# Splitting the large SBUF work tag in two: a 16-slot tag for the residual tiles, shared in the feed-forward phase with hidden tiles, weight sums and the first down-projection loads

A Trainium2 kernel in Tile, reviewed for correctness before it was run.

## The reference

~~~python
import jax, jax.numpy as jnp
from jax import lax
import numpy as np
D_MODEL = 1024
BATCH = 1
SEQ = 1024
DEPTH = 2
N_MIXERS = 2
HG_HEADS = 8
HG_DK = D_MODEL // HG_HEADS
HG_DV = D_MODEL // HG_HEADS
HG_KDIM = HG_HEADS * HG_DK
HG_VDIM = HG_HEADS * HG_DV
HG_CHUNK = 64
N_HGRN = (DEPTH + 1) // 2
LRU_WIDTH = D_MODEL
LRU_BLOCKS = 4
LRU_BW = LRU_WIDTH // LRU_BLOCKS
CONV_WIDTH = 4
LRU_C = 8.0
N_LRU = DEPTH // 2
D_FF = ((8 * D_MODEL // 3 + 255) // 256) * 256
EPS = 1e-6
kernel_name = "hgrn2_rglru_interleaved_trunk"
def rmsnorm(x, w):
    xf = x.astype(jnp.float32)
    y = xf * lax.rsqrt(jnp.mean(xf * xf, axis=-1, keepdims=True) + EPS) * w.astype(jnp.float32)
    return y.astype(x.dtype)
def hgrn2_mixer(h, w_in, lb, norm_w, w_out):
    B, S, _ = h.shape
    C = HG_CHUNK
    nc = S // C
    proj = h @ w_in
    q, fl, v, g = jnp.split(proj, [HG_KDIM, 2 * HG_KDIM, 2 * HG_KDIM + HG_VDIM], axis=-1)
    q = jax.nn.silu(q.astype(jnp.float32))
    fl = fl.astype(jnp.float32)
    lbv = lb.astype(jnp.float32)
    log_f = jnp.logaddexp(jnp.log(lbv), jnp.log1p(-lbv) + jax.nn.log_sigmoid(fl))
    k = (1.0 - lbv) * jax.nn.sigmoid(-fl)
    def to_chunks(t, d):
        return t.reshape(B, nc, C, HG_HEADS, d).transpose(1, 0, 3, 2, 4)
    qc = to_chunks(q, HG_DK)
    kc = to_chunks(k, HG_DK)
    vc = to_chunks(v.astype(jnp.float32), HG_DV)
    bc = jnp.cumsum(to_chunks(log_f, HG_DK), axis=3)
    causal = jnp.tril(jnp.ones((C, C), dtype=bool))[:, :, None]
    def step(state, inp):
        qb, kb, vb, bb = inp
        rel = bb[:, :, :, None, :] - bb[:, :, None, :, :]
        decay = jnp.exp(jnp.where(causal, rel, -jnp.inf))
        scores = jnp.einsum('bhtk,bhtsk,bhsk->bhts', qb, decay, kb)
        o = jnp.einsum('bhts,bhsv->bhtv', scores, vb) + jnp.einsum('bhtk,bhkv->bhtv', qb * jnp.exp(bb), state)
        b_last = bb[:, :, -1, :]
        state = jnp.exp(b_last)[..., None] * state + jnp.einsum(
            'bhsk,bhsv->bhkv', kb * jnp.exp(b_last[:, :, None, :] - bb), vb)
        return state, o
    s0 = jnp.zeros((B, HG_HEADS, HG_DK, HG_DV), jnp.float32)
    _, oc = lax.scan(step, s0, (qc, kc, vc, bc))
    o = oc.transpose(1, 0, 3, 2, 4).reshape(B, S, HG_HEADS, HG_DV)
    o = o * lax.rsqrt(jnp.mean(o * o, axis=-1, keepdims=True) + EPS) * norm_w.astype(jnp.float32)
    o = o.reshape(B, S, HG_VDIM) * jax.nn.silu(g.astype(jnp.float32))
    return o.astype(h.dtype) @ w_out
def rglru_mixer(h, w_in, conv_w, conv_b, wa, ba, wx, bx, lam, w_out):
    B, S, _ = h.shape
    proj = h @ w_in
    y, u = jnp.split(proj, [LRU_WIDTH], axis=-1)
    y = jax.nn.gelu(y.astype(jnp.float32))
    u = u.astype(jnp.float32)
    u_pad = jnp.pad(u, ((0, 0), (CONV_WIDTH - 1, 0), (0, 0)))
    cw = conv_w.astype(jnp.float32)
    uc = conv_b.astype(jnp.float32)
    for tap in range(CONV_WIDTH):
        uc = uc + u_pad[:, tap:tap + S, :] * cw[tap]
    ub = uc.reshape(B, S, LRU_BLOCKS, LRU_BW)
    r = jax.nn.sigmoid(jnp.einsum('bsnc,ncd->bsnd', ub, wa.astype(jnp.float32)).reshape(B, S, LRU_WIDTH)
                       + ba.astype(jnp.float32))
    ig = jax.nn.sigmoid(jnp.einsum('bsnc,ncd->bsnd', ub, wx.astype(jnp.float32)).reshape(B, S, LRU_WIDTH)
                        + bx.astype(jnp.float32))
    log_a = -LRU_C * r * jax.nn.softplus(-lam.astype(jnp.float32))
    a = jnp.exp(log_a)
    b_in = jnp.sqrt(-jnp.expm1(2.0 * log_a)) * (ig * uc)
    def combine(left, right):
        a1, b1 = left
        a2, b2 = right
        return a1 * a2, a2 * b1 + b2
    _, hs = lax.associative_scan(combine, (a, b_in), axis=1)
    return (hs * y).astype(h.dtype) @ w_out
def swiglu(h, w_in, w_out):
    gate, up = jnp.split(h @ w_in, [D_FF], axis=-1)
    return (jax.nn.silu(gate) * up) @ w_out
def setup_inputs(seed: int = 0) -> dict:
    key = jax.random.key(seed)
    ks = jax.random.split(key, 24)
    f32 = jnp.float32
    D = D_MODEL
    def nrm(k, shape, fan_in):
        return jax.random.normal(k, shape, f32) * (fan_in ** -0.5)
    x = jax.random.normal(ks[0], (BATCH, SEQ, D), f32)
    norm_mix = 1.0 + 0.02 * jax.random.normal(ks[1], (DEPTH, D), f32)
    norm_ffn = 1.0 + 0.02 * jax.random.normal(ks[2], (DEPTH, D), f32)
    norm_final = 1.0 + 0.02 * jax.random.normal(ks[3], (D,), f32)
    hgrn_w_in = nrm(ks[4], (N_HGRN, D, 2 * HG_KDIM + 2 * HG_VDIM), D)
    hgrn_lb = 0.1 * jax.random.normal(ks[5], (N_HGRN + 1, HG_KDIM), f32)
    hgrn_norm = 1.0 + 0.02 * jax.random.normal(ks[6], (N_HGRN, HG_DV), f32)
    hgrn_w_out = nrm(ks[7], (N_HGRN, HG_VDIM, D), HG_VDIM)
    lru_w_in = nrm(ks[8], (N_LRU, D, 2 * LRU_WIDTH), D)
    lru_conv_w = nrm(ks[9], (N_LRU, CONV_WIDTH, LRU_WIDTH), CONV_WIDTH)
    lru_conv_b = 0.01 * jax.random.normal(ks[10], (N_LRU, LRU_WIDTH), f32)
    lru_wa = nrm(ks[11], (N_LRU, LRU_BLOCKS, LRU_BW, LRU_BW), LRU_BW)
    lru_ba = 0.01 * jax.random.normal(ks[12], (N_LRU, LRU_WIDTH), f32)
    lru_wx = nrm(ks[13], (N_LRU, LRU_BLOCKS, LRU_BW, LRU_BW), LRU_BW)
    lru_bx = 0.01 * jax.random.normal(ks[14], (N_LRU, LRU_WIDTH), f32)
    a0 = jax.random.uniform(ks[15], (N_LRU, LRU_WIDTH), f32, 0.9, 0.999)
    s = a0 ** (1.0 / LRU_C)
    lru_lambda = jnp.log(s) - jnp.log1p(-s)
    lru_w_out = nrm(ks[16], (N_LRU, LRU_WIDTH, D), LRU_WIDTH)
    ffn_w_in = nrm(ks[17], (DEPTH, D, 2 * D_FF), D)
    ffn_w_out = nrm(ks[18], (DEPTH, D_FF, D), D_FF)
    return {"x": x, "norm_mix": norm_mix, "norm_ffn": norm_ffn, "norm_final": norm_final,
            "hgrn_w_in": hgrn_w_in, "hgrn_lb": hgrn_lb, "hgrn_norm": hgrn_norm, "hgrn_w_out": hgrn_w_out,
            "lru_w_in": lru_w_in, "lru_conv_w": lru_conv_w, "lru_conv_b": lru_conv_b,
            "lru_wa": lru_wa, "lru_ba": lru_ba, "lru_wx": lru_wx, "lru_bx": lru_bx,
            "lru_lambda": lru_lambda, "lru_w_out": lru_w_out,
            "ffn_w_in": ffn_w_in, "ffn_w_out": ffn_w_out}
def reference(x, norm_mix, norm_ffn, norm_final, hgrn_w_in, hgrn_lb, hgrn_norm, hgrn_w_out,
              lru_w_in, lru_conv_w, lru_conv_b, lru_wa, lru_ba, lru_wx, lru_bx, lru_lambda, lru_w_out,
              ffn_w_in, ffn_w_out):
    lb_all = jnp.cumsum(jax.nn.softmax(hgrn_lb.astype(jnp.float32), axis=0), axis=0)
    for l in range(DEPTH):
        j = l // N_MIXERS
        hn = rmsnorm(x, norm_mix[l])
        if l % N_MIXERS == 0:
            mix = hgrn2_mixer(hn, hgrn_w_in[j], lb_all[j], hgrn_norm[j], hgrn_w_out[j])
        else:
            mix = rglru_mixer(hn, lru_w_in[j], lru_conv_w[j], lru_conv_b[j], lru_wa[j], lru_ba[j],
                              lru_wx[j], lru_bx[j], lru_lambda[j], lru_w_out[j])
        x = x + mix
        x = x + swiglu(rmsnorm(x, norm_ffn[l]), ffn_w_in[l], ffn_w_out[l])
    return rmsnorm(x, norm_final)
_drawn_inputs = setup_inputs
def setup_inputs(seed=0):
    import zlib
    import numpy as np
    out = dict(_drawn_inputs(seed))
    spreads = {}
    factors = {'norm_ffn': 2.933,
     'norm_final': 27.164,
     'hgrn_lb': 6.736,
     'hgrn_norm': 4.136,
     'lru_ba': 200.0,
     'lru_bx': 64.0,
     'lru_conv_b': 8.0,
     'lru_wa': 3.044}
    for name, (base, spread) in spreads.items():
        noise = np.random.default_rng([zlib.crc32(name.encode()), seed]).standard_normal(out[name].shape)
        drawn = base * np.exp(spread * noise) if base else spread * noise
        out[name] = __import__('jax').numpy.asarray(drawn.astype(out[name].dtype))
    for name, factor in factors.items():
        out[name] = (out[name] * factor).astype(out[name].dtype)
    return out
~~~

## The kernel before

This version passed the check below.

Parts that the change does not touch are left out, as marked.

~~~python
import math
from contextlib import ExitStack
import concourse.bass as bass
import concourse.tile as tile
from concourse import mybir
from concourse.masks import make_identity
from concourse._compat import with_exitstack
F32 = mybir.dt.float32
F32R = mybir.dt.float32r
I32 = mybir.dt.int32
U8 = mybir.dt.uint8
AF = mybir.ActivationFunctionType
ALU = mybir.AluOpType
P = 128
H = 512
EPS = 1e-6
GELU_C = 0.7978845608028654
N_ST, N_OUT = 7000.0, 1500.0
BLO = "010"
DELAY = {
    "n10": (7000.0, 3000.0),
    "n11": (6400.0, 2500.0),
# ... lines 23 to 27 left out
TAILS = (1, 3)
GRP = 4
LASTO = ((0, 0), None, (1, 0), None, (0, 1), (1, 1))
G_PL = 5500.0
LATE = 1
LASTC = 2
N_F, N_G = 2000.0, 2000.0
XC = 8, 0
Q1, Q2, Q3, Q4 = 4000.0, 600.0, 9000.0, 4
W_AT = (4, 6)
AHEAD = 3
NBT = 1
BT = ("F", "slab")
WL = "01000"
G_LV, G_PK, G_PU, G_PO, LAG = 1300.0, 1000.0, 1500.0, 5500.0, 1000.0
@with_exitstack
def tile_trunk(
    ctx: ExitStack,
    tc: tile.TileContext,
    x: bass.AP,
    norm_mix: bass.AP,
    norm_ffn: bass.AP,
    norm_final: bass.AP,
    hgrn_w_in: bass.AP,
    hgrn_lb: bass.AP,
    hgrn_norm: bass.AP,
    hgrn_w_out: bass.AP,
    lru_w_in: bass.AP,
    lru_conv_w: bass.AP,
    lru_conv_b: bass.AP,
    lru_wa: bass.AP,
    lru_ba: bass.AP,
    lru_wx: bass.AP,
    lru_bx: bass.AP,
    lru_lambda: bass.AP,
    lru_w_out: bass.AP,
    ffn_w_in: bass.AP,
    ffn_w_out: bass.AP,
    out: bass.AP,
):
    nc = tc.nc
    _, S, D = x.shape
    KT = D // P
    NHALF = S // H
    CPH = H // P
    DFF = ffn_w_out.shape[1]
    NH = hgrn_w_in.shape[2] // (4 * P)
    NB = lru_wa.shape[1]
    cp = ctx.enter_context(tc.tile_pool(name="const", bufs=1))
    sp = ctx.enter_context(tc.tile_pool(name="work", bufs=2))
    ps = ctx.enter_context(tc.tile_pool(name="psum", bufs=8, space=bass.MemoryType.PSUM))
    dp = ctx.enter_context(tc.tile_pool(name="spill", bufs=1, space=bass.MemoryType.DRAM))
    keep = tc.keep_in_program_order
    fix = [True]
    def ordered(f):
        def g(*args, **kwargs):
            ins = f(*args, **kwargs)
            return keep(ins) if fix[0] else ins
        return g
    tt = ordered(nc.vector.tensor_tensor)
    ts = ordered(nc.vector.tensor_scalar)
    stt = ordered(nc.vector.scalar_tensor_tensor)
    vcopy = ordered(nc.vector.tensor_copy)
    act = ordered(nc.scalar.activation)
    dma = ordered(nc.sync.dma_start)
    mm = nc.tensor.matmul
    BUFS = {"slab": 73, "raw": 6, "whi": 6, "wlo": 6, "F": 1}
    def t2k(tag, name, dtype=F32):
        return sp.tile([P, H], dtype, tag=tag, name=name, bufs=BUFS.get(tag, 2))
    def slab(name, dtype=F32):
        return t2k("slab", name, dtype)
    def psb(name):
        return ps.tile([P, H], F32, tag="p", name=name, bufs=8)
    def pe(ins):
        return keep(ins)
    ident = cp.tile([P, P], F32, name="ident")
    make_identity(nc, ident[:])
    ones = cp.tile([P, P], F32, name="ones")
    nc.vector.memset(ones[:], 1.0)
    identi = cp.tile([P, P], U8, name="identi")
    nc.vector.tensor_copy(identi[:], ident[:])
    masks = {}
    def make_mask(m):
        mf = t2k("D", f"mf{m}")[:, :P]
        keep(nc.gpsimd.memset(mf, 0.0))
        v = mf.rearrange("p (b h m) -> p b h m", h=2, m=m)[:, :, 1, :]
        keep(nc.gpsimd.memset(v, 1.0))
        nb = P // (2 * m)
        keep(
            nc.gpsimd.affine_select(
                out=v, in_=v, pattern=[[-2 * m, nb], [0, m]], compare_op=ALU.is_ge, fill=0.0, base=0, channel_multiplier=1
            )
        )
        keep(
            nc.gpsimd.affine_select(
                out=v, in_=v, pattern=[[2 * m, nb], [0, m]], compare_op=ALU.is_ge, fill=0.0, base=m - 1, channel_multiplier=-1
            )
        )
        mi = cp.tile([P, P], U8, name=f"mask{m}")
        keep(nc.gpsimd.tensor_copy(mi[:], mf))
        masks[m] = mi
    xT = {}
    xd = {(d, half): dp.tile([P, H], F32, name=f"xd{d}_{half}") for half in range(NHALF) for d in range(KT)}
    def half_of(d, half):
        if (d, half) not in xT:
            xT[d, half] = slab(f"xT{d}_{half}")
        return xT[d, half][:]
    def put_away(d, half):
        nc.sync.dma_start(xd[d, half][:], half_of(d, half))
        del xT[d, half]
    def bring_back(ds, half):
        for d in ds:
            keep(nc.sync.dma_start(half_of(d, half), xd[d, half][:]))
    xr, sq0 = {}, {}
    def load_x(half, d):
        xr[half, d] = slab(f"xr{half}_{d}")
        dma(
            xr[half, d][:].rearrange("p (c f) -> p c f", f=P),
            x[0, half * H : (half + 1) * H, d * P : (d + 1) * P].rearrange("(c p) f -> p c f", p=P),
        )
    def turn_x(half, d):
        pt = psb(f"ptx{half}_{d}")
        for i in range(CPH):
            pe(nc.tensor.transpose(pt[:, i * P : (i + 1) * P], xr[half, d][:, i * P : (i + 1) * P], ident[:]))
        return pt
    def square_x(half, d):
        sq = t2k("A" if d else "u", f"sqx{half}_{d}")
        act(sq[:], xr[half, d][:], AF.Square)
        if d:
            keep(nc.gpsimd.tensor_tensor(sq0[half][:], sq0[half][:], sq[:], ALU.add))
        else:
            sq0[half] = sq
    def factors_x(half):
        st = sp.tile([P, CPH], F32, tag="st0", name=f"st0_{half}")
        sq = sq0[half][:].rearrange("p (c f) -> p c f", f=P)
        keep(nc.vector.tensor_reduce(st[:], sq, mybir.AxisListType.X, ALU.add))
        rs = cp.tile([P, CPH], F32, name=f"rsx{half}")
        vcopy(rs[:], rsqrt(f"n0{half}", st[:], 1.0 / D, CPH))
        return rs[:]
    def split(name, src, tag="slab", lo_engine=None, kept=False):
        hi = t2k({"slab": "slab", "w": "whi"}[tag], f"hi_{name}", F32R)
        lo = t2k({"slab": "slab", "w": "wlo"}[tag], f"lo_{name}", F32R)
        act(hi[:], src, AF.Copy)
        ins = (lo_engine.tensor_tensor if lo_engine else tt)(lo[:], src, hi[:], ALU.subtract)
        if kept:
            keep(ins)
        return hi, lo
    def halves(name, src, lo_engine=None):
        hi, lo = slab(f"hi_{name}", F32R), slab(f"lo_{name}", F32R)
        act(hi[:], src, AF.Copy)
        sub = (lo_engine or nc.vector).tensor_tensor
        return (hi, lo), lambda: keep(sub(lo[:], src, hi[:], ALU.subtract))
    def load(name, src):
        raw = t2k("raw", f"raw_{name}")
        w = raw[:]
        if len(src.shape) == 3:
            w = w.rearrange("p (k f) -> p k f", k=src.shape[1])
        dma(w, src)
        return raw[:]
    def w_cols(name, w, c0, tag="w", lo_engine=None):
        src = w[:, c0 : c0 + P].rearrange("(k p) f -> p k f", p=P)
        raws = [load(f"{name}_{j}", src[:, 4 * j : 4 * j + 4, :]) for j in range(KT // 4)]
        res = []
        for j, raw in enumerate(raws):
            hi, lo = split(f"{name}_{j}", raw, tag, lo_engine)
            res += [(hi[:, k * P : (k + 1) * P], lo[:, k * P : (k + 1) * P]) for k in range(4)]
        return res
    def w_row(name, w, r, lo_engine=None, tag="w"):
        raws = [load(f"{name}_{j}", w[r : r + P, j * H : (j + 1) * H]) for j in range(D // H)]
        res = []
        for j, raw in enumerate(raws):
            hi, lo = split(f"{name}_{j}", raw, tag, lo_engine)
            res += [(hi[:, k * P : (k + 1) * P], lo[:, k * P : (k + 1) * P]) for k in range(4)]
        return res
# ... lines 202 to 231 left out
    def rsqrt(name, src, scale, n):
        m = sp.tile([P, n], F32, tag="rs_m", name=f"rm_{name}")
        ts(m[:], src, scale, EPS, ALU.mult, ALU.add)
        yi = sp.tile([P, n], I32, tag="rs_i", name=f"ri_{name}")
        ts(yi[:], m[:].bitcast(I32), -0.5, 1597463007.0, ALU.mult, ALU.add)
        y = yi[:].bitcast(F32)
        for it in range(3):
            a = sp.tile([P, n], F32, tag="rs_a", name=f"ra_{name}_{it}")
            yn = sp.tile([P, n], F32, tag="rs_y", name=f"ry_{name}_{it}")
# ... lines 241 to 245 left out
    def norm_stats(name, half):
        acc = t2k("u", f"acc_{name}")
        act(acc[:], half_of(0, half), AF.Square)
        for d in range(1, KT):
            sq = t2k("A", f"sq_{name}_{d}")
            act(sq[:], half_of(d, half), AF.Square)
            tt(acc[:], acc[:], sq[:], ALU.add)
# ... lines 253 to 257 left out
    def row_scale(name, rs, n_bc):
        dg = sp.tile([P, CPH, P], F32, tag="slab", name=f"dg_{name}", bufs=BUFS["slab"])
# ... lines 260 to 283 left out
    def norm_strassen(name, wname, wi, half):
# ... lines 285 to 295 left out
        if half == 0:
# ... lines 297 to 302 left out
            return
        b11, b21 = sops["f"][:K2], sops["f"][K2:]
        pool = nc.gpsimd.tensor_tensor
        b12, t = [], []
        def part(key, j, src, on_pool=False):
            r, low = halves(f"{key}_{nm}_{j}", src[:], nc.gpsimd if on_pool else None)
            def end():
                low()
# ... lines 311 to 320 left out
        def step_t2(j):
            keep(tt(t[j][:], t[j][:], b11[j][:], ALU.add))
            return part("t2", j, t[j])
        low = None
# ... lines 325 to 337 left out
        for j in range(K2):
            pool(b11[j][:], b12[j][:], b11[j][:], ALU.subtract)
            pool(b21[j][:], t[j][:], b21[j][:], ALU.subtract)
        for key, v in (("t1", b11), ("t4", b21)):
            for j in range(K2):
                part(key, j, v[j], key == "t4")()
# ... lines 344 to 361 left out
    def hgrn(norms, after):
        w_in, w_out = hgrn_w_in[0], hgrn_w_out[0]
        KD = NH * P
        operand, side, second, factors, raws = norms
        ws0, omlb = [], []
        ats = [sp.tile([P, CPH, P], F32, tag="slab", name=f"at{i}", bufs=BUFS["slab"]) for i in range(2)]
        n_at = [0]
        state = {}
        def core(h, half, hd, qt, ft, kt, vt, sink, flags):
# ... lines 371 to 379 left out
            )
            qp = t2k("D", f"qp_{nm}")
            tt(qp[:], qt[:], ft[:], ALU.mult)
            yield G_LV
# ... lines 384 to 436 left out
            pu = psb(f"pu_{nm}")
            vs = lambda c: vt[c // 2][:, (c % 2) * 2 * P + hd * P : (c % 2) * 2 * P + (hd + 1) * P]
            Ss = [state.get(h)]
            St = slab(f"S_{nm}")
# ... lines 441 to 454 left out
            for c in range(CPH):
                pe(mm(ct(po, c), at[:, c, :], vs(c), start=True, stop=Ss[c] is None))
                if Ss[c] is not None:
                    pe(mm(ct(po, c), ct(qp, c), Ss[c], start=False, stop=True))
            sq = t2k("A", f"osq_{nm}")
            act(sq[:], po[:], AF.Square)
            ss = sp.tile([P, CPH], F32, tag="ss", name=f"ss_{nm}")
# ... lines 462 to 477 left out
            for c in range(CPH):
                pe(nc.tensor.transpose(ct(pt, c), ct(on, c), ident[:]))
            og = t2k("B", f"og_{nm}")
            stt(og[:], pt[:], pc("hn", 0), flags["g"][:], ALU.mult, ALU.mult)
            sink[half] = split(f"o{nm}", og[:])
# ... lines 483 to 485 left out
        def drain_tail(n=0):
            for c in cores[: max(len(cores) - n, 0)]:
                while c in cores and not c[2]["tail"]:
                    step(c)
        def value_split(hp, j, raw, lo_engine=None):
            hi, lo = split(f"v{hp}_{j}", raw, "w", lo_engine, bool(lo_engine))
            return [(hi[:, k * 2 * P : (k + 1) * 2 * P], lo[:, k * 2 * P : (k + 1) * 2 * P]) for k in range(2)]
        def value_weights(hp):
            raws = [value_load(hp, j) for j in range(KT // 2)]
            return [w for j, raw in enumerate(raws) for w in value_split(hp, j, raw)]
        def values_out(hp, half, c2, pv):
            vt = slab(f"vt_{hp}_{half}_{c2}")
# ... lines 498 to 525 left out
        def values(hp, half, wv):
# ... lines 527 to 536 left out
            return vt
        def unit(h, half, hd, ws, vt, sink):
            wf, wq, wg = ws
            nm = f"{h}_{half}"
# ... lines 541 to 544 left out
            def silu(o, name):
                sg = t2k("A", f"sg_{name}")
                act(sg[:], o[:], AF.Sigmoid)
                tt(o[:], o[:], sg[:], ALU.mult)
# ... lines 549 to 551 left out
            drain_tail(1)
            ft = t2k("E", f"f_{nm}")
            if not omlb:
                omlb.append(lower_bounds())
            act(kt[:], kt[:], AF.Sigmoid, scale=-1.0)
            ts(kt[:], kt[:], omlb[0][:, h : h + 1], None, ALU.mult)
            ts(ft[:], kt[:], -1.0, 1.0, ALU.mult, ALU.add)
            qt = t2k("B", f"q_{nm}")
            projected("q", wq, qt)
            silu(qt, f"q{nm}")
# ... lines 562 to 571 left out
            else:
                drain(1)
            cores.append([core(h, half, hd, qt, ft, kt, vt, sink, flags), clock[0] + LAG, flags])
            return gate if late else None
        def out_w(hp, j, tag="w"):
            res = []
            for h in (2 * hp, 2 * hp + 1):
                hi, lo = split(f"ho{h}_{j}", load(f"ho{h}_{j}", w_out[h * P : (h + 1) * P, j * H : (j + 1) * H]), tag, nc.gpsimd)
                res.append((hi, lo))
            return res
        def out_half(hps, j, wss, hf):
            G = H // P
            pos = [psb(f"ho_{hps[0]}_{j * G + i}_{hf}") for i in range(G)] if len(hps) > 1 else [None] * G
            for n, (hp, ws) in enumerate(zip(hps, wss)):
                sk = sinks[2 * hp : 2 * hp + 2]
                first, end = n == 0, n == len(hps) - 1
                for i in range(G):
                    while cores and any(hf not in t for t in sk):
                        step(cores[0])
                    pos[i] = pos[i] or psb(f"ho_{hp}_{j * G + i}_{hf}")
                    q = slice(i * P, (i + 1) * P)
                    ops = [((w[0][:, q], w[1][:, q]), (t[hf][0][:], t[hf][1][:])) for w, t in zip(ws, sk)]
# ... lines 594 to 600 left out
        for h in range(NH):
            if h == 2:
                rates.extend(decay_rates())
            hp, hd = h // 2, h % 2
            sink = {}
            sinks.append(sink)
            if hd == 0:
                wv = value_weights(hp) if h else []
                if h == 0:
# ... lines 610 to 620 left out
            fix[0] = False
            gates = [unit(h, 0, hd, ws, vts[0], sink)]
            if h == 0:
                while len(hn[1]) < KT:
                    step(factors.job)
                vts.append(values(hp, 1, wv))
            gates.append(unit(h, 1, hd, ws, vts[1], sink))
            for g in gates:
                if g:
                    g()
            if hd == 0 and 0 < h < NH - 2:
                for j in range(D // H):
                    out_pair(hp - 1, j, out_w(hp - 1, j))
# ... lines 634 to 663 left out
    def lru(norms, after):
        w_in, w_out = lru_w_in[0], lru_w_out[0]
        TB = lru_wa.shape[2] // P
        W = NB * TB * P
        tails, carry = {}, {}
        nhz, ncz = rates
        def conv_half(n, half, ws):
            res = []
            for i in range(TB):
# ... lines 673 to 683 left out
                if half + 1 < NHALF:
                    tails[c] = sp.tile([P, 3], F32, tag="tail", name=f"tail_{nm}")
# ... lines 686 to 702 left out
        def recur(n, ucs, y2s, res, hold):
            wab = []
            for gname, w in (("a", lru_wa[0]), ("x", lru_wx[0])):
                raw = load(f"{gname}{n}", w[n].rearrange("(k p) f -> p k f", p=P))
                wab.append(split(f"{gname}{n}", raw, "w", nc.gpsimd))
            for half in range(NHALF):
                gates, ths = [], []
                for i in range(TB):
                    c = n * TB + i
                    nm = f"{c}_{half}"
                    for gi, bname in enumerate(("ba", "bx")):
                        pg = psb(f"pg{gi}_{nm}")
                        wh, wl = wab[gi]
                        cols = [slice((k * TB + i) * P, (k * TB + i + 1) * P) for k in range(TB)]
                        us = [ucs[half][k][1] for k in range(TB)]
                        gemm(
                            pg[:],
                            [((wh[:, q], wl[:, q]), (u[0][:], u[1][:])) for q, u in zip(cols, us)],
                        )
                        g = t2k("E" if gi else "B", f"gt{gi}_{nm}")
                        keep(act(g[:], pg[:], AF.Sigmoid, bias=pc(bname, c)))
                        gates.append(g)
                for i in range(TB):
                    c = n * TB + i
                    ths.append(t2k("D", f"th_{c}_{half}"))
                    keep(act(ths[i][:], gates[2 * i][:], AF.Tanh, scale=nhz[:, c : c + 1]))
                for i in range(TB):
# ... lines 730 to 735 left out
                for i in range(TB):
# ... lines 737 to 742 left out
                    tt(th[:], th[:], ig[:], ALU.mult)
                    hs = t2k("A", f"hs_{nm}")
                    nc.vector.tensor_tensor_scan(
                        hs[:], r[:], th[:], carry[c][:] if half else 0.0, ALU.mult, ALU.add
                    )
                    if half + 1 < NHALF:
                        carry[c] = sp.tile([P, 1], F32, tag="carry", name=f"carry_{nm}")
# ... lines 750 to 765 left out
        def project_w(n, tag="w"):
            return [w_row(f"lo{n}_{i}", w_out, (n * TB + i) * P, nc.gpsimd, tag) for i in range(TB)]
        finish(norms[0])
        prev = None
        for n in range(NB):
# ... lines 771 to 794 left out
            if n == NB - 1:
                wl = project_w(n, "slab")
                rec = recur(n, ucs, y2s, my, hold)
                for what in LASTO:
                    if not what:
                        next(rec, None)
                        continue
                    i, half = what
                    wys[i] = wys.get(i) or gelu_w(c0 + i)
                    y2s[what] = gelu2(c0 + i, half, wys[i])
                    if what in hold:
                        mixed(n, i, half, y2s, my, hold)
                next(rec, None)
                break
            for half in recur(n, ucs, y2s, my, hold):
                for i in range(1, TB):
                    if (i, half) in y2s:
                        continue
                    wys[i] = wys.get(i) or gelu_w(c0 + i)
                    y2s[i, half] = gelu2(c0 + i, half, wys[i])
                    mixed(n, i, half, y2s, my, hold)
            if n < NB - 1:
                prev = my
        ws = project_w(NB - 2)
        project(NB - 2, prev, ws, [0])
        project(NB - 1, my, wl, [0])
        n0 = start(after(0))
        for d0 in range(0, KT, GRP):
            pos = [psb(f"po_l_{d0 + i}_1") for i in range(GRP)]
            for part, m, w in ((0, prev, ws), (1, my, wl)):
                for i in range(GRP):
                    ops = [(wt[d0 + i], (m[k, 1][0][:], m[k, 1][1][:])) for k, wt in enumerate(w)]
                    gemm(pos[i][:], ops, part == 0, part == 1, True)
            for i in range(GRP):
                add_x(d0 + i, 1, pos[i])
        return [n0, start(after(1))]
    def ffn(l, norms, after):
        w_in, w_out = ffn_w_in[l], ffn_w_out[l]
        NF = DFF // P
        K2 = KT // 2
        add = nc.gpsimd.tensor_tensor
        spilled = lambda n: [dp.tile([P, H], F32, name=f"{n}d{l}_{j}") for j in range(NF // 2)]
        hd = {k: spilled(f"h{k}") for k in ("b11", "b21", "b22", "t1", "t2", "t3", "t4")}
        wd = {k: spilled(f"w{k}") for k in ("s1", "s2", "s3", "s4")}
        def products(pts, name, srcs, op, first=True, w_lo=None):
            ws = [split(f"{name}_{i}", src, "w", w_lo) for i, src in enumerate(srcs)]
            for k in range(K2):
                q = slice(k * P, (k + 1) * P)
                while len(sops.get(op, ())) <= k:
                    step(norms[1])
                for pt, (hi, lo) in zip(pts, ws):
                    xh, xl = sops[op][k]
                    gemm(pt[:], [((hi[:, q], lo[:, q]), (xh[:], xl[:]))], first and k == 0, True, True)
        def product(pt, name, src, op, first=True):
            products([pt], name, [src], op, first)
        def quarter(f, up, j):
            src = w_in[j * D // 2 : (j + 1) * D // 2, up * DFF + f * P : up * DFF + (f + 1) * P]
            return load(f"fi{l}_{f}_{up}_{j}", src.rearrange("(k p) f -> p k f", p=P))
        def begin(f, c11=None):
            nm = f"{l}_{f}"
            c11 = c11 or slab(f"c11_{nm}")
            a11, a12 = quarter(f, 0, 0), quarter(f, 0, 1)
            pa, pb = psb(f"pa_{nm}"), psb(f"pb_{nm}")
            w_lo = nc.gpsimd if f < 3 and BLO[f] == "1" else None
            products([pa], f"a11_{nm}", [a11], "11", True, w_lo)
            products([pb], f"a12_{nm}", [a12], "21", True, w_lo)
            act(c11[:], pa[:], AF.Copy)
            tt(c11[:], c11[:], pb[:], ALU.add)
            act(c11[:], c11[:], AF.Silu)
            return a11, a12, pa, c11
        def sums(f, a11, a12):
            a21, a22 = quarter(f, 1, 0), quarter(f, 1, 1)
            s1, s2 = t2k("D", f"s1_{l}_{f}")[:], t2k("E", f"s2_{l}_{f}")[:]
            add(s1, a21, a22, ALU.add)
            add(s2, s1, a11, ALU.subtract)
            add(a12, a12, s2, ALU.subtract)
            add(a11, a11, a21, ALU.subtract)
            return s1, s2, a11, a12, a22
        hidden, later = {}, []
        def spill(where, t):
            nc.sync.dma_start(where[:], t)
        def store(f, half, t):
            key = f"b{f % 2 + 1}{2 - half}"
            hidden[f, half] = t
            if key != "b12":
                spill(hd[key][f // 2], t[:])
            if (f ^ 1, half ^ 1) in hidden and len([k for k in hidden if k[0] // 2 == f // 2]) == 4:
                later.append((x_sums, f // 2))
        def x_sums(j):
            b12, b11, b22, b21 = [hidden.pop((f, half))[:] for f in (2 * j, 2 * j + 1) for half in range(2)]
            add(b11, b12, b11, ALU.subtract)
            spill(hd["t1"][j], b11)
            add(b12, b22, b12, ALU.subtract)
            spill(hd["t3"][j], b12)
            add(b22, b22, b11, ALU.subtract)
            spill(hd["t2"][j], b22)
            add(b21, b21, b22, ALU.subtract)
            spill(hd["t4"][j], b21)
        def w_sums(j):
            a = {}
            for r in range(2):
                for c in range(2):
                    a[r, c] = slab(f"da{l}_{j}_{r}{c}")
                    src = w_out[(2 * j + c) * P : (2 * j + c + 1) * P, r * H : (r + 1) * H]
                    nc.sync.dma_start(a[r, c][:], src)
            a11, a12, a21, a22 = [a[k][:] for k in ((0, 0), (0, 1), (1, 0), (1, 1))]
            add(a22, a21, a22, ALU.add)
            spill(wd["s1"][j], a22)
            add(a21, a11, a21, ALU.subtract)
            spill(wd["s3"][j], a21)
            add(a11, a22, a11, ALU.subtract)
            spill(wd["s2"][j], a11)
            add(a12, a12, a11, ALU.subtract)
            spill(wd["s4"][j], a12)
        def sums_due():
            while later:
                f, j = later.pop(0)
                f(j)
        def rest(f, a11, a12, pa, c11):
            nm = f"{l}_{f}"
            s1, s2, s3, s4, a22 = sums(f, a11, a12)
            pc_, pd = psb(f"pc_{nm}"), psb(f"pd_{nm}")
            product(pa, f"s2_{nm}", s2, "t2", False)
            sums_due()
            u2 = slab(f"u2_{nm}")
            act(u2[:], pa[:], AF.Copy)
            product(pc_, f"s1_{nm}", s1, "t1")
            product(pa, f"s3_{nm}", s3, "t3", False)
            u3 = t2k("u", f"u3_{nm}")
            act(u3[:], pa[:], AF.Copy)
            c22 = t2k("u", f"c22_{nm}")
            tt(c22[:], u3[:], pc_[:], ALU.add)
            product(pd, f"a22_{nm}", a22, "t4")
            tt(u3[:], u3[:], pd[:], ALU.subtract)
            tt(c11[:], c11[:], u3[:], ALU.mult)
            store(f, 0, c11)
            product(pc_, f"s4_{nm}", s4, "22", False)
            tt(u2[:], u2[:], pc_[:], ALU.add)
            act(u2[:], u2[:], AF.Silu)
            tt(u2[:], u2[:], c22[:], ALU.mult)
            store(f, 1, u2)
        def rest_pair(begun):
            F2 = range(len(begun))
            ss = [sums(f, *begun[f][:2]) for f in F2]
            banks = lambda n: [psb(f"{n}_{l}_{f}") for f in F2]
            col = lambda i: [t[i] for t in ss]
            p3, p7 = banks("p3"), banks("p7")
            products(p3, f"s4_{l}", col(3), "22", True, WLO[0])
            products(p7, f"s3_{l}", col(2), "t3", True, WLO[1])
            pas = [b[2] for b in begun]
            products(pas, f"s2_{l}", col(1), "t2", False, WLO[2])
            u2, u3 = [], []
            for f in F2:
                u2.append(slab(f"u2_{l}_{f}"))
                u3.append(t2k("u", f"u3_{l}_{f}"))
                act(u2[f][:], pas[f][:], AF.Copy)
                tt(u3[f][:], u2[f][:], p7[f][:], ALU.add)
                tt(u2[f][:], u2[f][:], p3[f][:], ALU.add)
            p5, p4 = banks("p5"), banks("p4")
            products(p5, f"s1_{l}", col(0), "t1", True, WLO[3])
            for f in F2:
                tt(u2[f][:], u2[f][:], p5[f][:], ALU.add)
                act(u2[f][:], u2[f][:], AF.Silu)
                c22 = t2k("slab", f"c22_{l}_{f}")
                tt(c22[:], u3[f][:], p5[f][:], ALU.add)
                tt(c22[:], c22[:], u2[f][:], ALU.mult)
                store(f, 1, c22)
            products(p4, f"a22_{l}", col(4), "t4", True, WLO[4])
            for f in F2:
                c11 = begun[f][3]
                tt(u3[f][:], u3[f][:], p4[f][:], ALU.subtract)
                tt(c11[:], c11[:], u3[f][:], ALU.mult)
                store(f, 0, c11)
        NJ, DG, TAIL = NF // 2, KT // 2, TAILS[l]
        sub, plus = ALU.subtract, ALU.add
        def fetch(name, src):
            t = slab(f"ld_{name}")
            keep(nc.sync.dma_start(t[:], src))
            return t[:]
        def w_part(name, f, cols):
            return fetch(name, w_out[f * P : (f + 1) * P, cols * H : (cols + 1) * H])
        def pair(name, wsrc, xsrc, w_lo, tag):
            w = split(f"w{name}", wsrc, tag, w_lo)
            return w, split(f"x{name}", xsrc)
        def mul(pt, ops, first=False, tiles=range(DG), c=slice(0, H)):
            (wh, wl), (xh, xl) = ops
            for i in tiles:
                q = slice(i * P, (i + 1) * P)
                gemm(pt[i][:, c], [((wh[:, q], wl[:, q]), (xh[:, c], xl[:, c]))], first, True, True, c_ns(c))
        def c_ns(c):
            return 648.0 * (c.stop - c.start) / H
        def loads(r, j):
            nm = f"{l}_{r}_{j}"
            top, bot = 2 * j, 2 * j + 1
            if r == 0:
                a11, b11 = w_part(f"a11{nm}", top, 0), fetch(f"b11{nm}", hd["b11"][j][:])
                return a11, b11, w_part(f"a12{nm}", bot, 0), fetch(f"b21{nm}", hd["b21"][j][:])
            if r == 3:
                return w_part(f"a22{nm}", bot, 1), fetch(f"t4{nm}", hd["t4"][j][:])
            keys = (("s2", "t2"), ("s1", "t1")) if r == 1 else (("s3", "t3"), ("s4", "b22"))
            return [fetch(f"{k}{nm}", d[k][j][:]) for ks in keys for k, d in zip(ks, (wd, hd))]
        def items(n, r, j, ld):
            nm = f"{l}_{r}_{j}"
            tag = "w" if r == 0 and j < 2 else "slab"
            first = pair(f"1{nm}", ld[0], ld[1], None if n < 2 else nc.gpsimd, tag)
            return first, pair(f"2{nm}", ld[2], ld[3], None, tag) if len(ld) > 2 else None
        def close_a(r):
            for i in range(DG):
                d, half = [(i, 1), (i, 0), (DG + i, 0), (DG + i, 1)][r]
                add_x(d, half, pa[i])
        def close_b(r):
            for i in range(DG):
                d, half = [(i, 1), (DG + i, 0), (i, 0)][r]
                add_x(d, half, pb[i])
        seq = [(r, j) for r in range(4) for j in range(NJ)]
        lds, its = {}, {}
        backs = {(0, 6): [(0, 1)], (1, 6): [(0, 0), (DG, 0)], (3, 4): [(DG, 1)]}
        def ahead(n, n_ld):
            for m in range(n_ld + 1):
                if n + m < len(seq) and n + m not in lds:
                    for d, half in backs.get(seq[n + m], ()):
                        bring_back(range(d, d + DG), half)
                    lds[n + m] = loads(*seq[n + m])
            if n < len(seq) and n not in its:
                its[n] = items(n, *seq[n], lds[n])
        WLO = [nc.gpsimd if c == "1" else None for c in WL]
        finish(norms[0])
        ex = [t2k(BT[i], f"c11_{l}_{2 + i}") for i in range(NBT)]
        begun = [begin(0), begin(1)] + [begin(2 + i, ex[i]) for i in range(NBT)]
        finish(norms[1])
        rest_pair(begun[:2])
        for f in range(2, 2 + NBT):
            rest(f, quarter(f, 0, 0), quarter(f, 0, 1), *begun[f][2:])
        made = []
        for f in range(2 + NBT, NF - 1):
            if f % 2 or f in (4, 8):
                later.append((w_sums, len(made)))
                made.append(f)
            rest(f, *begin(f))
        b0 = begin(NF - 1)
        for n in range(2):
            lds[n] = loads(*seq[n])
        rest(NF - 1, *b0)
        for n in range(2):
            its[n] = items(n, *seq[n], lds[n])
        sops.clear()
        pa, pb = [[psb(f"p{n}_{l}_{i}") for i in range(DG)] for n in "ab"]
        res = []
        late = None
        ahead(0, 3)
        for n, (r, j) in enumerate(seq):
            ahead(n + 1, 3)
            ahead(n + 2, 3)
            if n == 2:
                sums_due()
            for m in (3, 4, 5) if r == 3 else ():
                ahead(n + m, 1)
# ... lines 1052 to 1054 left out
            elif n == len(seq) - 1:
                NC = CPH // LASTC if l else CPH
# ... lines 1057 to 1075 left out
            late = ib and (r, j, ib)
            if j == NJ - 1 and (l == 0 or r < 3):
                close_a(r)
        return res if l else res + [start(after(1))]
    accs = {}
    def final_squares(half, ds, c0, n):
        q = slice(c0 * P, (c0 + n) * P)
        if half not in accs:
            accs[half] = t2k("u", f"accf{half}")
        acc = accs[half][:, q]
        for d in ds:
# ... lines 1087 to 1089 left out
            else:
                sq = t2k("A", f"sqf{half}_{d}_{c0}")[:, : n * P]
                act(sq, xs, AF.Square)
                if d == KT - 1:
# ... lines 1094 to 1099 left out
    def final(half, c0=0, n=CPH, first=0):
# ... lines 1101 to 1112 left out
        for i in range(n):
            t0 = half * H + (c0 + i) * P
            for g in range(KT // 4):
# ... lines 1116 to 1119 left out
                ot = slab(f"ot{nm}_{i}_{g}")
                if g % 2 and (half == 0 or c0):
                    ts(ot[:], pt[:], rs[:, i : i + 1], None, ALU.mult)
                else:
# ... lines 1124 to 1143 left out
    ]
    mix_rows = t2k("A", "mix_rows")[: 2 * KT, :P]
    dma(mix_rows, norm_mix.rearrange("l (k p) -> (l k) p", p=P))
    mix = cp.tile([P, 2 * KT], F32, name="mix")
    nrows = sum(v.shape[0] for _, v in vecs)
    prm = cp.tile([P, nrows], F32, name="prm")
    col = {"mix": 0}
    def load_rows():
        r0 = 0
        for name, v in vecs:
            dma(rows[r0 : r0 + v.shape[0], :], v)
            col[name] = r0
            r0 += v.shape[0]
    def turn_rows(o, src, n):
        pt = psb("prm_ps")
        pe(nc.tensor.transpose(pt[:, :n], src[:n, :], ident[:n, :n]))
        vcopy(o[:, :n], pt[:, :n])
    def pc(name, i):
# ... lines 1162 to 1165 left out
    def small(name, n=KT):
        return cp.tile([P, n], F32, name=name)
    def value_load(hp, j):
        src = hgrn_w_in[0][:, 2 * NH * P + hp * 2 * P : 2 * NH * P + (hp + 1) * 2 * P]
        return load(f"v{hp}_{j}", src.rearrange("(k p) f -> p k f", p=P)[:, 2 * j : 2 * j + 2, :])
    class factors:
        rs, bc, job = {}, {}, None
# ... lines 1173 to 1216 left out
    for d in range(KT):
        load_x(0, d)
        if d % 2 == 0:
            raws.append(value_load(0, d // 2))
    rows = t2k("F", "rows")[:, :P]
    for d in range(KT):
        load_x(1, d)
# ... lines 1224 to 1230 left out
_INS = [
# ... lines 1232 to 1235 left out
_OUTS = [((1, 1024, 1024), "float32")]
def kernel(**inputs):
# ... lines 1238 to 1244 left out
    for name in _INS:
        a = _np.ascontiguousarray(inputs[name])
        arrays[f"in_{name}_dram"] = a
        args.append(nc.dram_tensor(f"in_{name}_dram", a.shape, _mybir.dt.from_np(a.dtype), kind="ExternalInput").ap())
    for i, (shape, dtype) in enumerate(_OUTS):
        dt = _mybir.dt.from_np(_np.dtype(dtype))
        args.append(nc.dram_tensor(f"out_{i}_dram", shape, dt, kind="ExternalOutput").ap())
# ... lines 1252 to 1256 left out
~~~

## The change

The 73 general 2 KiB slots are divided into 57 `slab` slots and 16 `x` slots. The residual tiles `xT` (8 feature tiles by 2 halves) get a tag of their own. While they are spilled to DRAM during the feed-forward block, the same 16 slots hold `c11`, `u2`, the `w_sums` tiles and the first two rounds of down-projection loads. The arithmetic and the total SBUF footprint stay the same.

~~~diff
--- before.py
+++ after.py
@@ -90,9 +90,9 @@
     vcopy = ordered(nc.vector.tensor_copy)
     act = ordered(nc.scalar.activation)
     dma = ordered(nc.sync.dma_start)
     mm = nc.tensor.matmul
-    BUFS = {"slab": 73, "raw": 6, "whi": 6, "wlo": 6, "F": 1}
+    BUFS = {"slab": 57, "x": 16, "raw": 6, "whi": 6, "wlo": 6, "F": 1}
     def t2k(tag, name, dtype=F32):
         return sp.tile([P, H], dtype, tag=tag, name=name, bufs=BUFS.get(tag, 2))
     def slab(name, dtype=F32):
         return t2k("slab", name, dtype)
@@ -129,9 +129,9 @@
     xT = {}
     xd = {(d, half): dp.tile([P, H], F32, name=f"xd{d}_{half}") for half in range(NHALF) for d in range(KT)}
     def half_of(d, half):
         if (d, half) not in xT:
-            xT[d, half] = slab(f"xT{d}_{half}")
+            xT[d, half] = t2k("x", f"xT{d}_{half}")
         return xT[d, half][:]
     def put_away(d, half):
         nc.sync.dma_start(xd[d, half][:], half_of(d, half))
         del xT[d, half]
@@ -851,9 +851,9 @@
             src = w_in[j * D // 2 : (j + 1) * D // 2, up * DFF + f * P : up * DFF + (f + 1) * P]
             return load(f"fi{l}_{f}_{up}_{j}", src.rearrange("(k p) f -> p k f", p=P))
         def begin(f, c11=None):
             nm = f"{l}_{f}"
-            c11 = c11 or slab(f"c11_{nm}")
+            c11 = c11 or t2k("x", f"c11_{nm}")
             a11, a12 = quarter(f, 0, 0), quarter(f, 0, 1)
             pa, pb = psb(f"pa_{nm}"), psb(f"pb_{nm}")
             w_lo = nc.gpsimd if f < 3 and BLO[f] == "1" else None
             products([pa], f"a11_{nm}", [a11], "11", True, w_lo)
@@ -893,9 +893,9 @@
         def w_sums(j):
             a = {}
             for r in range(2):
                 for c in range(2):
-                    a[r, c] = slab(f"da{l}_{j}_{r}{c}")
+                    a[r, c] = t2k("x", f"da{l}_{j}_{r}{c}")
                     src = w_out[(2 * j + c) * P : (2 * j + c + 1) * P, r * H : (r + 1) * H]
                     nc.sync.dma_start(a[r, c][:], src)
             a11, a12, a21, a22 = [a[k][:] for k in ((0, 0), (0, 1), (1, 0), (1, 1))]
             add(a22, a21, a22, ALU.add)
@@ -915,9 +915,9 @@
             s1, s2, s3, s4, a22 = sums(f, a11, a12)
             pc_, pd = psb(f"pc_{nm}"), psb(f"pd_{nm}")
             product(pa, f"s2_{nm}", s2, "t2", False)
             sums_due()
-            u2 = slab(f"u2_{nm}")
+            u2 = t2k("x", f"u2_{nm}")
             act(u2[:], pa[:], AF.Copy)
             product(pc_, f"s1_{nm}", s1, "t1")
             product(pa, f"s3_{nm}", s3, "t3", False)
             u3 = t2k("u", f"u3_{nm}")
@@ -944,9 +944,9 @@
             pas = [b[2] for b in begun]
             products(pas, f"s2_{l}", col(1), "t2", False, WLO[2])
             u2, u3 = [], []
             for f in F2:
-                u2.append(slab(f"u2_{l}_{f}"))
+                u2.append(t2k("x", f"u2_{l}_{f}"))
                 u3.append(t2k("u", f"u3_{l}_{f}"))
                 act(u2[f][:], pas[f][:], AF.Copy)
                 tt(u3[f][:], u2[f][:], p7[f][:], ALU.add)
                 tt(u2[f][:], u2[f][:], p3[f][:], ALU.add)
@@ -966,14 +966,14 @@
                 tt(c11[:], c11[:], u3[f][:], ALU.mult)
                 store(f, 0, c11)
         NJ, DG, TAIL = NF // 2, KT // 2, TAILS[l]
         sub, plus = ALU.subtract, ALU.add
-        def fetch(name, src):
-            t = slab(f"ld_{name}")
+        def fetch(name, src, tag="slab"):
+            t = t2k(tag, f"ld_{name}")
             keep(nc.sync.dma_start(t[:], src))
             return t[:]
-        def w_part(name, f, cols):
-            return fetch(name, w_out[f * P : (f + 1) * P, cols * H : (cols + 1) * H])
+        def w_part(name, f, cols, tag="slab"):
+            return fetch(name, w_out[f * P : (f + 1) * P, cols * H : (cols + 1) * H], tag)
         def pair(name, wsrc, xsrc, w_lo, tag):
             w = split(f"w{name}", wsrc, tag, w_lo)
             return w, split(f"x{name}", xsrc)
         def mul(pt, ops, first=False, tiles=range(DG), c=slice(0, H)):
@@ -986,10 +986,11 @@
         def loads(r, j):
             nm = f"{l}_{r}_{j}"
             top, bot = 2 * j, 2 * j + 1
             if r == 0:
-                a11, b11 = w_part(f"a11{nm}", top, 0), fetch(f"b11{nm}", hd["b11"][j][:])
-                return a11, b11, w_part(f"a12{nm}", bot, 0), fetch(f"b21{nm}", hd["b21"][j][:])
+                tag = "x" if j < 2 else "slab"
+                a11, b11 = w_part(f"a11{nm}", top, 0, tag), fetch(f"b11{nm}", hd["b11"][j][:], tag)
+                return a11, b11, w_part(f"a12{nm}", bot, 0, tag), fetch(f"b21{nm}", hd["b21"][j][:], tag)
             if r == 3:
                 return w_part(f"a22{nm}", bot, 1), fetch(f"t4{nm}", hd["t4"][j][:])
             keys = (("s2", "t2"), ("s1", "t1")) if r == 1 else (("s3", "t3"), ("s4", "b22"))
             return [fetch(f"{k}{nm}", d[k][j][:]) for ks in keys for k, d in zip(ks, (wd, hd))]
~~~

## The check

The check is the build for the chip, then a run in the instruction-level simulator with its race detector on. The run must end, and the outputs must be finite and agree with the reference within bounds. The ways it can end:

A. it passes
B. a data race: two accesses to the same memory (SBUF, PSUM or DRAM) that nothing orders, a PSUM bank conflict among them
C. a semaphore race: a wait that different increments can meet, or an increment or clear that is not ordered with a wait and can change what the wait sees
D. deadlock or hang: instructions wait on each other for ever, whether the build finds the cycle, the simulator stops, or the run times out
E. NaN or inf turns up in an output or on the way
F. wrong values: finite, but they differ from the reference by more than the check allows
G. a read of memory that was never written or still holds another tile's data, or an access out of bounds
H. the build refuses the kernel: no space, an operand or instruction that the hardware rules do not allow, or a check of the builder such as low-precision accumulation
I. the chip stops the program with an error

## The review, before the run

The change moves tiles between tags and leaves the arithmetic alone. The main risk is therefore slot liveness: how many tiles of each tag must be live at once, in code order.

**Space.** 57 + 16 = 73 slots of 2 KiB, as before, so the pool does not grow.

**Tag `x`, 16 slots.**
- The residual needs KT * NHALF = 16, an exact fit.
- `backs` brings back all 16 tiles during the down projection, so all of them are away in the middle of the block.
- At `begin(0)` and `begin(1)`, eight half-1 residual tiles plus two `c11` make 10. This assumes the elided half-0 norm has already put its tiles away. `c11` of f=2 uses tag `F`.
- In the steady loop there are four hidden tiles, the next `c11` and `u2`, and four `da` tiles. That is at most about 14.
- Around `rest(NF - 1, *b0)` there are `c11`/`u2` of f=20 and f=21 plus eight early loads, so 12.
- `items` then consumes the loads, and `bring_back` for (0, 6) adds 4. `x_sums(10)` runs at `n == 2`, before the other 12 residual tiles return. This is safe.

**Tag `slab`, 57 slots.** With DFF = 2816, NF = 22 and K2 = 4.
- The Strassen operands in `sops` have seven keys: 11, 21, 22, t1, t2, t3, t4. Each has four k-tiles with a hi and a lo part, and `halves` takes both from `slab`. That is 7 * 4 * 2 = 56 tiles.
- `finish(norms[1])` stands before `rest_pair`, so all 56 exist by then. Every later f reads them again, up to f=21, so none can be released early. One slot remains.
- Building the last t4 part needs 54 + 1 source + 2 = 57, which just fits.
- `rest_pair` still has `c22 = t2k("slab", f"c22_{l}_{f}")`, once for each f in (0, 1). Its neighbour `u2` moved to `x`; this tile did not.
- `store(f, 1, c22)` puts both in `hidden`. They are read as `b11` and `b21` by `x_sums(0)`, which is only called from `sums_due()` inside `rest(2)`. Both must be live: 56 + 2 = 58 against 57.

**Can reordering free a slot first?**
- `c22` of f=1 waits for the slot of `c22` of f=0.
- That tile's last read is `add(b22, b22, b11, ALU.subtract)`, where `b22` is the finished `c11` of f=1.
- That `c11` needs `tt(u3[f][:], u3[f][:], p4[f][:], ALU.subtract)`, which overwrites `u3[1]`.
- `c22` of f=1 must read `u3[1]` first: `tt(c22[:], u3[f][:], p5[f][:], ALU.add)`. The cycle closes.
- An operand slot cannot free either, since its last reader is at f=21. `u` has two slots, and `u3[1]` stays held, so `rest(2)` cannot obtain both `u3` and `c22` in that tag. The held PSUM banks block later work soon after.

The old 73 slots had room: 56 operands plus two each of `c11`, `u2` and `c22` is 62.

**Other checks.**
- Races: Tile still derives the semaphores from tile accesses, and the DRAM spills are pool tiles. No new unordered pair appears.
- PSUM: `psb` and its eight banks are unchanged.
- Shapes and dtypes: every moved tile is [128, 512] F32 in both tags.
- Uninitialised reads: every moved tile is written by an activation, a copy or a DMA before it is read.
- Numerics: unchanged if the kernel builds.
- The mixers' `slab` peak with 57 slots cannot be counted from the visible lines. An excess there would fail the same way.

The place that deserves the least trust is the pair of `c22` tiles in `rest_pair`, with one free `slab` slot. The slot cycle should be reported while the kernel is built.

Chances: A 9%, B 1%, C 1%, D 84%, E 0.5%, F 1%, G 1%, H 2%, I 0.5%.
Forecast: D.

## The result

The version deadlocked.

~~~text
DeadlockException: Deadlock detected!
Tile c22_0_1_6632 (needed by I-6633, InstTensorTensor from kernel.py::84) is waiting for a slot of tag 'slab' of pool 'work' (bufs=57); all of that tag's slots are held by c22_0_0_6626, hi_22_n11_0_6294, hi_22_n11_1_6303, hi_22_n11_2_6326, hi_22_n11_3_6336, hi_b_n10_0_5924, hi_b_n10_1_5931, hi_b_n10_2_5938, hi_b_n10_3_5945, hi_b_n10_4_5952, hi_b_n10_5_5959, hi_b_n10_6_5966, hi_b_n10_7_5973, hi_t1_n11_0_6426, hi_t1_n11_1_6430, hi_t1_n11_2_6434, hi_t1_n11_3_6438, hi_t2_n11_0_6398, hi_t2_n11_1_6403, hi_t2_n11_2_6408, hi_t2_n11_3_6413, hi_t3_n11_0_6350, hi_t3_n11_1_6368, hi_t3_n11_2_6382, hi_t3_n1 [cut]
Tile c22_0_2_6749 (needed by I-6750, InstTensorTensor from kernel.py::84) is waiting for a slot of tag 'u' of pool 'work' (bufs=2); all of that tag's slots are held by u3_0_1_6584, u3_0_2_6747.
Tile hi_a22_0_3_0_6913 (needed by I-6915, InstActivation from kernel.py::84) is waiting for a slot of tag 'whi' of pool 'work' (bufs=6); all of that tag's slots are held by hi_a11_0_3_0_6796, hi_a12_0_3_0_6812, hi_s1_0_3_0_6877, hi_s2_0_3_0_6843, hi_s3_0_3_0_6893, hi_s4_0_2_0_6769.
Tile raw_fi0_5_0_0_7123 (needed by I-7124, InstDMACopy from kernel.py::84) is waiting for a slot of tag 'raw' of pool 'work' (bufs=6); all of that tag's slots are held by raw_fi0_3_0_1_6792, raw_fi0_3_1_1_6833, raw_fi0_4_0_0_6953, raw_fi0_4_0_1_6955, raw_fi0_4_1_0_6994, raw_fi0_4_1_1_6996.
If the tiles on a line above must be live at the same time, raise bufs= for their tag or give some of them another tag.
  line 1253, in kernel: with _tile.TileContext(nc) as tc:
~~~

## The repair

A later version passed the same check. Against the failing version:

~~~diff
--- before.py
+++ after.py
@@ -949,19 +949,19 @@
                 u3.append(t2k("u", f"u3_{l}_{f}"))
                 act(u2[f][:], pas[f][:], AF.Copy)
                 tt(u3[f][:], u2[f][:], p7[f][:], ALU.add)
                 tt(u2[f][:], u2[f][:], p3[f][:], ALU.add)
             p5, p4 = banks("p5"), banks("p4")
             products(p5, f"s1_{l}", col(0), "t1", True, WLO[3])
             for f in F2:
                 tt(u2[f][:], u2[f][:], p5[f][:], ALU.add)
                 act(u2[f][:], u2[f][:], AF.Silu)
-                c22 = t2k("slab", f"c22_{l}_{f}")
+                c22 = t2k("x", f"c22_{l}_{f}")
                 tt(c22[:], u3[f][:], p5[f][:], ALU.add)
                 tt(c22[:], c22[:], u2[f][:], ALU.mult)
                 store(f, 1, c22)
             products(p4, f"a22_{l}", col(4), "t4", True, WLO[4])
             for f in F2:
                 c11 = begun[f][3]
                 tt(u3[f][:], u3[f][:], p4[f][:], ALU.subtract)
                 tt(c11[:], c11[:], u3[f][:], ALU.mult)
                 store(f, 0, c11)
~~~

## Why

**The arithmetic.** The change cut tag `slab` from 73 slots to 57 with `"slab": 57, "x": 16` and moved several users to `x`. In `rest_pair` one user stayed behind: `c22 = t2k("slab", f"c22_{l}_{f}")`. That loop runs over f = 0 and 1, so it wants two slots.

At that point the Strassen operands fill nearly the whole tag. `sops` holds seven sets (11, 21, 22, t1, t2, t3, t4) of four k-tiles, each with a hi and a lo part: 7 * 4 * 2 = 56. `begin` (11 and 21) and `rest` (the other five) read them again for every later f through `products`, so none is released early. 56 plus the two `c22` is 58, against 57.

The tool's first line agrees. The waiter is `c22_0_1_6632`, and the printed holders are `c22_0_0_6626` and operand tiles such as `hi_22_n11_0_6294` and `hi_b_n10_0_5924`. The list is cut, so not all of the 56 operands are seen.

**The cycle, in code order.**
1. `c22` of f=0 takes the last slot and goes into `hidden` through `store(f, 1, c22)`.
2. `c22` of f=1 comes next. Its first write, `tt(c22[:], u3[f][:], p5[f][:], ALU.add)`, is the waiting InstTensorTensor.
3. Later, in the third loop of `rest_pair`, `tt(u3[f][:], u3[f][:], p4[f][:], ALU.subtract)` overwrites `u3` of f=1. It must follow the read in step 2. `c11` of f=1 is finished from that result.
4. Later still, `sums_due()` in `rest` of f=2 runs `x_sums(0)`. There `b11` is `c22` of f=0 and `b22` is `c11` of f=1. The last read of `b11` is `add(b22, b22, b11, ALU.subtract)`.

So step 2 waits for the slot that step 4 frees, step 4 needs step 3, and step 3 must follow step 2. Reordering other ready work cannot break this.

**The other three lines of the message.** They name later code.
- `c22_0_2` belongs to `rest` of f=2. It waits for tag `u`, held by `u3_0_1` and `u3_0_2`. `u3_0_1` is stuck because step 2 has not read it.
- In tag `whi`, `hi_s4_0_2_0` feeds `product(pc_, f"s4_{nm}", s4, "22", False)`. That product accumulates into the bank that `c22_0_2` must read first.
- The remaining `whi` holders and the `raw` line belong to f=3 and later. They are not traced one by one here.

**The repair.** It is a single line: `c22 = t2k("x", f"c22_{l}_{f}")`. The peak of `slab` in `rest_pair` falls to the 56 operands, and the two long-lived `c22` tiles join `c11` and `u2` in `x`. This is a cure: the tiles that must live together now have slots, and the later version passed. No other line differs. The counts of `u`, `whi` and `raw` were left alone, so those waits were consequences.

**Not settled.** The peak of `x` cannot be fully counted, because some lines are left out; that 16 suffices rests on the passing run. Raising `slab` to 58 would meet this count too, but whether SBUF has room for one more slot is not shown (not run).

## On a chip

The build stops with `DeadlockException` at `with _tile.TileContext(nc) as tc:`, so no program reaches a chip. The wait is a true cycle in the code, not only a checker's objection; the Trainium skill's page "Debugging Trainium Hangs" lists an unsatisfiable set of dependencies among the causes of a hang.

## The review in hindsight

The review named the fault and the right letter. The deciding step was to count the tag that had shrunk and not only the new one: 56 operands from `sops`, then the one user in `rest_pair` that had stayed, "56 + 2 = 58 against 57". It then asked whether reordering could free a slot and closed the cycle through `u3[1]`. The message shows the same pair of `c22` tiles, and also the predicted jam of tag `u` in `rest` of f=2.

Two side counts were firmer than their support. "Building the last t4 part needs 54 + 1 source + 2 = 57, which just fits" depends on the body of `part`, much of which is left out. "The old 73 slots had room: 56 operands plus two each of `c11`, `u2` and `c22` is 62" leaves out any `xT` tiles still resident then, although those also sat in `slab` before the change. The old version's pass, not that sum, shows there was room. Neither affects the verdict. The PSUM jam it added does not appear in the message.

## What to carry to other kernels

When a slot pool is divided into two tags, recount the tag that shrank at its fullest point, for every user that stays in it. List the long-lived tiles first, then the tiles made before the first of them is released: here 56 operands plus two `c22` met 57 slots, although the total of 73 was unchanged. When a build reports several waits, place them in code order and start with the earliest; here curing that one alone cleared the other three.
